# Reordering of the first-operand transposes against the residual output and the operand sums in the second half of the w_o stage, ahead of the two MLP stages

A Trainium2 kernel in Tile, reviewed for correctness before it was run.

## The reference

~~~python
import math
import jax, jax.numpy as jnp
from jax import lax
import numpy as np
D_MODEL = 1024
BATCH = 1
SEQ = 1024
DEPTH = 1
MEM_LEN = 256
DIFF_HEADS = 8
DIFF_HEAD_DIM = 64
DIFF_V_DIM = 2 * DIFF_HEAD_DIM
DIFF_QK_WIDTH = DIFF_HEADS * 2 * DIFF_HEAD_DIM
DIFF_WIDTH = DIFF_HEADS * DIFF_V_DIM
CONV_WIDTH = D_MODEL
CONV_K = 3
MEM_HEADS = 4
MEM_HEAD_DIM = 256
MEM_WIDTH = MEM_HEADS * MEM_HEAD_DIM
N_BRANCH = 3
D_FF = 4 * D_MODEL
Q_BLOCK = 128
NORM_EPS = 1e-6
MASK_VALUE = -1e30
SPLIT_SIZES = (DIFF_QK_WIDTH, DIFF_QK_WIDTH, DIFF_WIDTH, 3 * CONV_WIDTH, MEM_WIDTH, N_BRANCH * D_MODEL)
SPLIT_POINTS = tuple(int(v) for v in np.cumsum(SPLIT_SIZES)[:-1])
PROJ_WIDTH = int(sum(SPLIT_SIZES))
kernel_name = "hybrid_diffattn_shortconv_memxattn_block"
def rms_norm(x, g):
    xf = x.astype(jnp.float32)
    y = xf * lax.rsqrt(jnp.mean(xf * xf, axis=-1, keepdims=True) + NORM_EPS)
    return (y * g.astype(jnp.float32)).astype(x.dtype)
def diff_attention(q_d, k_d, v_d, lam, q_norm_g, k_norm_g):
    B, S = q_d.shape[0], q_d.shape[1]
    q = rms_norm(q_d.reshape(B, S, DIFF_HEADS, 2, DIFF_HEAD_DIM), q_norm_g)
    q = q * jnp.asarray(DIFF_HEAD_DIM ** -0.5, q.dtype)
    k = rms_norm(k_d.reshape(B, S, DIFF_HEADS, 2, DIFF_HEAD_DIM), k_norm_g)
    v = v_d.reshape(B, S, DIFF_HEADS, DIFF_V_DIM)
    nb = S // Q_BLOCK
    q_blocks = jnp.moveaxis(q.reshape(B, nb, Q_BLOCK, DIFF_HEADS, 2, DIFF_HEAD_DIM), 1, 0)
    key_pos = jnp.arange(S)
    def one_block(args):
        q_blk, blk = args
        s = jnp.einsum('bqhcd,bkhcd->bhcqk', q_blk, k).astype(jnp.float32)
        q_pos = blk * Q_BLOCK + jnp.arange(Q_BLOCK)
        causal = key_pos[None, :] <= q_pos[:, None]
        s = jnp.where(causal, s, MASK_VALUE)
        p = jax.nn.softmax(s, axis=-1)
        a = p[:, :, 0] - lam * p[:, :, 1]
        return jnp.einsum('bhqk,bkhe->bqhe', a.astype(v.dtype), v)
    o = lax.map(one_block, (q_blocks, jnp.arange(nb)))
    return jnp.moveaxis(o, 0, 1).reshape(B, S, DIFF_HEADS, DIFF_V_DIM)
def short_gated_conv(conv_in, conv_w):
    x_c, gate_b, gate_c = jnp.split(conv_in, 3, axis=-1)
    inner = gate_c * x_c
    y = lax.conv_general_dilated(
        inner, conv_w[:, None, :], window_strides=(1,), padding=[(CONV_K - 1, 0)],
        dimension_numbers=('NWC', 'WIO', 'NWC'), feature_group_count=CONV_WIDTH)
    return gate_b * y
def memory_attention(q_m, mem_n, w_mem_kv, mq_norm_g, mk_norm_g):
    B, S = q_m.shape[0], q_m.shape[1]
    M = mem_n.shape[1]
    kv = mem_n @ w_mem_kv
    k_m, v_m = jnp.split(kv, 2, axis=-1)
    q = rms_norm(q_m.reshape(B, S, MEM_HEADS, MEM_HEAD_DIM), mq_norm_g)
    q = q * jnp.asarray(MEM_HEAD_DIM ** -0.5, q.dtype)
    k = rms_norm(k_m.reshape(B, M, MEM_HEADS, MEM_HEAD_DIM), mk_norm_g)
    v = v_m.reshape(B, M, MEM_HEADS, MEM_HEAD_DIM)
    s = jnp.einsum('bshd,bmhd->bhsm', q, k).astype(jnp.float32)
    p = jax.nn.softmax(s, axis=-1)
    o = jnp.einsum('bhsm,bmhd->bshd', p.astype(v.dtype), v)
    return o.reshape(B, S, MEM_WIDTH)
def hybrid_layer(x, mem, lam_init, norm_mix_g, norm_mem_g, w_in, b_gate, q_norm_g, k_norm_g,
                 lam_q1, lam_k1, lam_q2, lam_k2, subln_g, w_attn_o, conv_w, w_conv_o,
                 w_mem_kv, mq_norm_g, mk_norm_g, w_mem_o, w_o, norm_mlp_g, w_mlp_in, w_mlp_out):
    B, S, D = x.shape
    h = rms_norm(x, norm_mix_g)
    proj = h @ w_in
    q_d, k_d, v_d, conv_in, q_m, gate_logits = jnp.split(proj, SPLIT_POINTS, axis=-1)
    lam = (jnp.exp(jnp.sum(lam_q1.astype(jnp.float32) * lam_k1.astype(jnp.float32)))
           - jnp.exp(jnp.sum(lam_q2.astype(jnp.float32) * lam_k2.astype(jnp.float32)))
           + lam_init)
    o = diff_attention(q_d.reshape(B, S, DIFF_HEADS, -1), k_d.reshape(B, S, DIFF_HEADS, -1),
                       v_d.reshape(B, S, DIFF_HEADS, -1), lam, q_norm_g, k_norm_g)
    o = rms_norm(o, subln_g) * jnp.asarray(1.0 - lam_init, o.dtype)
    y_attn = o.reshape(B, S, DIFF_WIDTH) @ w_attn_o
    y_conv = short_gated_conv(conv_in, conv_w) @ w_conv_o
    mem_n = rms_norm(mem, norm_mem_g)
    y_mem = memory_attention(q_m, mem_n, w_mem_kv, mq_norm_g, mk_norm_g) @ w_mem_o
    g = jax.nn.sigmoid((gate_logits + b_gate).astype(jnp.float32)).astype(x.dtype)
    g = g.reshape(B, S, N_BRANCH, D)
    merged = g[:, :, 0] * y_attn + g[:, :, 1] * y_conv + g[:, :, 2] * y_mem
    x = x + merged @ w_o
    h2 = rms_norm(x, norm_mlp_g)
    x = x + jnp.square(jax.nn.relu(h2 @ w_mlp_in)) @ w_mlp_out
    return x
def setup_inputs(seed: int = 0) -> dict:
    key = jax.random.key(seed)
    ks = jax.random.split(key, 26)
    f32 = jnp.float32
    L = DEPTH
    def nrm(k, shape, scale):
        return jax.random.normal(k, shape, f32) * scale
    def gain(k, shape):
        return 1.0 + 0.05 * jax.random.normal(k, shape, f32)
    return {
        'x': nrm(ks[0], (BATCH, SEQ, D_MODEL), 1.0),
        'mem': nrm(ks[1], (BATCH, MEM_LEN, D_MODEL), 1.0),
        'norm_mix_g': gain(ks[2], (L, D_MODEL)),
        'norm_mem_g': gain(ks[3], (L, D_MODEL)),
        'w_in': nrm(ks[4], (L, D_MODEL, PROJ_WIDTH), D_MODEL ** -0.5),
        'b_gate': nrm(ks[5], (L, N_BRANCH * D_MODEL), 0.1),
        'q_norm_g': gain(ks[6], (L, DIFF_HEAD_DIM)),
        'k_norm_g': gain(ks[7], (L, DIFF_HEAD_DIM)),
        'lam_q1': nrm(ks[8], (L, DIFF_HEAD_DIM), 0.1),
        'lam_k1': nrm(ks[9], (L, DIFF_HEAD_DIM), 0.1),
        'lam_q2': nrm(ks[10], (L, DIFF_HEAD_DIM), 0.1),
        'lam_k2': nrm(ks[11], (L, DIFF_HEAD_DIM), 0.1),
        'subln_g': gain(ks[12], (L, DIFF_V_DIM)),
        'w_attn_o': nrm(ks[13], (L, DIFF_WIDTH, D_MODEL), DIFF_WIDTH ** -0.5),
        'conv_w': nrm(ks[14], (L, CONV_K, CONV_WIDTH), CONV_K ** -0.5),
        'w_conv_o': nrm(ks[15], (L, CONV_WIDTH, D_MODEL), CONV_WIDTH ** -0.5),
        'w_mem_kv': nrm(ks[16], (L, D_MODEL, 2 * MEM_WIDTH), D_MODEL ** -0.5),
        'mq_norm_g': gain(ks[17], (L, MEM_HEAD_DIM)),
        'mk_norm_g': gain(ks[18], (L, MEM_HEAD_DIM)),
        'w_mem_o': nrm(ks[19], (L, MEM_WIDTH, D_MODEL), MEM_WIDTH ** -0.5),
        'w_o': nrm(ks[20], (L, D_MODEL, D_MODEL), D_MODEL ** -0.5),
        'norm_mlp_g': gain(ks[21], (L, D_MODEL)),
        'w_mlp_in': nrm(ks[22], (L, D_MODEL, D_FF), D_MODEL ** -0.5),
        'w_mlp_out': nrm(ks[23], (L, D_FF, D_MODEL), D_FF ** -0.5),
    }
def reference(x, mem, norm_mix_g, norm_mem_g, w_in, b_gate, q_norm_g, k_norm_g,
              lam_q1, lam_k1, lam_q2, lam_k2, subln_g, w_attn_o, conv_w, w_conv_o,
              w_mem_kv, mq_norm_g, mk_norm_g, w_mem_o, w_o, norm_mlp_g, w_mlp_in, w_mlp_out):
    for l in range(DEPTH):
        lam_init = 0.8 - 0.6 * math.exp(-0.3 * l)
        x = hybrid_layer(x, mem, lam_init, norm_mix_g[l], norm_mem_g[l], w_in[l], b_gate[l],
                         q_norm_g[l], k_norm_g[l], lam_q1[l], lam_k1[l], lam_q2[l], lam_k2[l],
                         subln_g[l], w_attn_o[l], conv_w[l], w_conv_o[l], w_mem_kv[l],
                         mq_norm_g[l], mk_norm_g[l], w_mem_o[l], w_o[l], norm_mlp_g[l],
                         w_mlp_in[l], w_mlp_out[l])
    return x
_drawn_inputs = setup_inputs
def setup_inputs(seed=0):
    import zlib
    import numpy as np
    out = dict(_drawn_inputs(seed))
    spreads = {}
    factors = {'norm_mem_g': 8.0,
     'k_norm_g': 2.818,
     'lam_k1': 24.24,
     'lam_q2': 8.0,
     'subln_g': 12.867,
     'mq_norm_g': 8.0,
     'mk_norm_g': 8.0,
     'norm_mlp_g': 3.69}
    for name, (base, spread) in spreads.items():
        noise = np.random.default_rng([zlib.crc32(name.encode()), seed]).standard_normal(out[name].shape)
        drawn = base * np.exp(spread * noise) if base else spread * noise
        out[name] = __import__('jax').numpy.asarray(drawn.astype(out[name].dtype))
    for name, factor in factors.items():
        out[name] = (out[name] * factor).astype(out[name].dtype)
    return out
~~~

## The kernel before

This version deadlocked:

~~~text
DeadlockException: Deadlock detected!
Tile w1_16236 (needed by I-16237, InstTensorCopy from kernel.py::701) is waiting for a slot of tag 'wop' of pool 'xp' (bufs=3); all of that tag's slots are held by w1_16077, w1_16156, w1_16171.
Tile xn_15522 (needed by I-16131, InstActivation from kernel.py::748) is waiting for a slot of tag 'c' of pool 'xp' (bufs=7); all of that tag's slots are held by xn_15515, xn_15516, xn_15517, xn_15518, xn_15519, xn_15520, xn_15521.
Tile w1raw_16366 (needed by I-16367, InstDMACopy from kernel.py::65) is waiting for a slot of tag 'wraw' of pool 'xp' (bufs=4); all of that tag's slots are held by w1raw_16154, w1raw_16169, w1raw_16234, w1raw_16301.
If the tiles on a line above must be live at the same time, raise bufs= for their tag or give some of them another tag.
  line 997, in kernel: with _tile.TileContext(nc, schedule_with_timeline_sim=True) as tc:
~~~

Parts that the change does not touch are left out, as marked.

~~~python
import math
from contextlib import ExitStack
import concourse.bass as bass
import concourse.tile as tile
from concourse import mybir
from concourse.masks import make_identity
from concourse._compat import with_exitstack
F32 = mybir.dt.float32
F32R = mybir.dt.float32r
BF16 = mybir.dt.bfloat16
AF = mybir.ActivationFunctionType
ALU = mybir.AluOpType
AX = mybir.AxisListType
PSUM = bass.MemoryType.PSUM
DRAM = bass.MemoryType.DRAM
P = 128
D = 1024
S = 1024
NT = S // P
KT = D // P
HEADS = 8
HD = 64
MEM = 256
MH = 4
MHD = 256
DFF = 4096
EPS = 1e-6
MASK = -1e30
BIG = 3.0e38
LAM_INIT = 0.8 - 0.6 * math.exp(-0.3 * 0)
# ... lines 31 to 34 left out
SLOTS = {"s": 22, "m": 8, "fw": 4}
# ... lines 36 to 38 left out
def tile_hybrid_block(ctx: ExitStack, tc: tile.TileContext, x, mem, norm_mix_g, norm_mem_g, w_in, b_gate,
# ... lines 40 to 42 left out
    V, A, G = nc.vector, nc.scalar, nc.gpsimd
    def after(ins, prev):
        kind = mybir.DependencyInfo(mybir.DependencyClass.NoSync, mybir.DependencyReason.DATA)
        tc.add_manual_dep(ins.ins, prev.ins.name, kind, reason="order")
# ... lines 47 to 71 left out
    const = ctx.enter_context(tc.tile_pool(name="const", bufs=1))
    dram = ctx.enter_context(tc.tile_pool(name="dram", bufs=1, space=DRAM))
    sm = ctx.enter_context(tc.tile_pool(name="sm", bufs=1))
    old = ctx.enter_context(ExitStack())
    pool = old.enter_context(tc.tile_pool(name="pool", bufs=1))
    psum = old.enter_context(tc.tile_pool(name="psum", bufs=2, space=PSUM))
    def slot(name, dtype=F32R, shape=(P, S), tag="s"):
        return pool.tile(list(shape), dtype, tag=tag, bufs=SLOTS[tag], name=name)
    def rowt(name, dtype=F32):
        return pool.tile([P, S], dtype, tag="e", bufs=3, name=name)
    def rawt(name, shape=(P, S)):
        return pool.tile(list(shape), F32, tag="raw", bufs=3, name=name)
    def whs(name):
        return pool.tile([P, 384], F32R, tag="wh", bufs=18, name=name)
    def small(tag, shape, dtype=F32, bufs=2):
        return pool.tile(list(shape), dtype, tag=tag, bufs=bufs, name=tag)
    def ps_mm(n=512):
        return psum.tile([P, n], F32, tag="mm", name="ps_mm")
    def ps_sc(n=S):
        return psum.tile([P, n], F32, tag="sc", name="ps_sc")
    def ps_tr():
        return psum.tile([P, 4, P], F32, tag="tr", name="ps_tr")
    ident = const.tile([P, P], F32, name="ident")
    make_identity(nc, ident)
    mask = const.tile([P, S], BF16, name="mask")
# ... lines 97 to 102 left out
    mhalf = const.tile([P, 4], F32, name="mhalf")
    G.memset(mhalf, -0.5)
    warm = const.tile([P, 1], F32, name="warm")
    A.activation(warm, mhalf[:, 0:1], AF.Exp)
    def col(name, src, n):
        t = const.tile([P, n], F32, name=name)
# ... lines 109 to 111 left out
    def row(name, src, n):
        t = const.tile([P, n], F32, name=name)
# ... lines 114 to 116 left out
    def rstd_of(ss, n, width, tag):
        r = sm.tile([P, width], F32, tag=tag, bufs=3, name="r")
# ... lines 119 to 190 left out
    def norm_rows(xt, g_row, step=D):
        ss = sm.tile([P, 1], F32, tag="ss1", bufs=3, name="ss")
# ... lines 193 to 202 left out
    m_dram = dram.tile([KT, P, S], F32, name="m_dram")
    c_dram = dram.tile([KT, P, S], F32, name="c_dram")
    o_dram = dram.tile([KT, P, S], F32, name="o_dram")
    z_dram = dram.tile([3, KT, P, S], F32, name="z_dram")
    NG = DFF // 512
    sw1 = [dram.tile([D // 2, DFF // 2], F32, name=f"sw1{i}") for i in range(4)]
    sw2 = [dram.tile([DFF // 2, D // 2], F32, name=f"sw2{i}") for i in range(4)]
# ... lines 210 to 235 left out
    def normed(ps):
        ss = sm.tile([P, 1], F32, tag="ss1", bufs=3, name="ss")
# ... lines 238 to 242 left out
    mg = const.tile([P, 3, 2], F32, name="mg")
# ... lines 244 to 330 left out
    gqk = const.tile([P, 4], F32, name="gqk")
# ... lines 332 to 342 left out
    ls = const.tile([P, 4], F32, name="ls")
# ... lines 344 to 347 left out
    neglam = const.tile([P, 1], F32, name="neglam")
# ... lines 349 to 353 left out
    cw = const.tile([P, 3, KT], F32, name="cw")
# ... lines 355 to 424 left out
    mg_dram = dram.tile([KT, P, S], F32, name="mg_dram")
# ... lines 426 to 489 left out
    def qkv(s):
# ... lines 491 to 506 left out
        ss = sm.tile([P, 4], F32, tag="ss4", bufs=2, name="ss4")
# ... lines 508 to 534 left out
    def scores(s):
# ... lines 536 to 539 left out
        sums = st["sums"] = sm.tile([P, 4], F32, tag="sums", bufs=4, name="sums")
        negm = sm.tile([P, 2], F32, tag="negm", bufs=2, name="negm")
# ... lines 542 to 557 left out
        ratio = sm.tile([P, 1], F32, tag="ratio", bufs=2, name="ratio")
# ... lines 559 to 578 left out
    def values(s):
# ... lines 580 to 590 left out
        ss = sm.tile([P, 1], F32, tag="ss1", bufs=3, name="ss")
# ... lines 592 to 629 left out
    for i in range(nq):
# ... lines 631 to 647 left out
        negm = sm.tile([P, 1], F32, tag="negm1", bufs=2, name="negm")
        V.tensor_reduce(out=negm, in_=sc, axis=AX.X, op=ALU.max, negate=True)
        sums = sm.tile([P, 2], F32, tag="sums1", bufs=3, name="sums")
# ... lines 651 to 682 left out
        run(stream, fill[2])
        values(s)
        if s % 3 == 1:
            run(jobs, 1)
        run(stream, fill[3])
    run(stream, 24)
    o_out(ns - 1)
    run(stream)
    run(jobs)
    x2_dram = dram.tile([NT, P, S], F32, name="x2_dram")
    old.close()
    ORDER = (1, 2, 6, 5, 7, 4, 3)
    u_dram = dram.tile([8, NG, P, 2, 512], F32, name="u_dram")
    def sub(eng, out, a, b):
        eng.tensor_tensor(out=out, in0=a, in1=b, op=ALU.subtract)
    def add(eng, out, a, b):
        eng.tensor_tensor(out=out, in0=a, in1=b, op=ALU.add)
    def split(hl, raw, eng):
        A.copy(out=hl[:, 0], in_=raw)
        sub(eng, hl[:, 1], raw, f(hl)[:, 0])
    xp = ctx.enter_context(tc.tile_pool(name="xp", bufs=1, reuse_waits="tile"))
    bp = ctx.enter_context(tc.tile_pool(name="bp", bufs=1, space=PSUM, reuse_waits="tile"))
    def banks(tag):
        return bp.tile([P, 2, 512], F32, tag=tag, bufs=2, name=tag)
    def x8(name, shape):
        return xp.tile([P, *shape], F32R, tag="x", bufs=14, name=name)
    def wpair(name, n):
        return xp.tile([P, 2, 1024 // n, n], F32R, tag="wop", bufs=3, name=name)
    def raw4(name, n):
        return xp.tile([P, 1024 // n, n], F32, tag="wraw", bufs=4, name=name)
    def blk(name, tag):
        return xp.tile([P, 2, 512], F32, tag=tag, bufs={"sn": 3, "c": 7}[tag], name=name)
    def half_blk(name):
        return xp.tile([P, 512], F32, tag="t", bufs=4, name=name)
    wo_op = [x8(f"wo{k}", (2, 1024)) for k in range(KT)]
    m_op = {}
    xn = {t: blk("xn", "c") for t in range(NT)}
    m_op[1] = [x8("mT1", (2, 2, 512)) for _ in range(2)] + [wpair("mT1", 512) for _ in range(2)]
    m_op[0] = [x8("mT0", (2, 2, 512)) for _ in range(4)]
    tq = {t: half_blk("t2") for t in range(4, NT)}
    xr = {}
    def load_m(hf, kk):
        r = raw4("mraw", 512)
        load(r, mg_dram[2 * kk:2 * kk + 2, :, hf * 512:(hf + 1) * 512].rearrange("k p n -> p k n"))
        split(m_op[hf][kk], r, V)
    def load_wo(k):
        r = raw4("woraw", 1024)
        load(r, w_o[k * P:(k + 1) * P, :].rearrange("p (o n) -> p o n", o=1))
        split(wo_op[k], r[:, 0, :], V)
    def load_x(t):
        xr[t] = blk("xr", "sn").rearrange("p h n -> p (h n)")
        load(xr[t], x[t * P:(t + 1) * P, :])
    g2_row = xp.tile([P, S], F32, tag="g2", bufs=1, name="g2_row")
    def wo_mm(ps, t, ks):
        for h in range(2):
            for k in ks:
                for a, b in ((0, 0), (0, 1), (1, 0)):
                    T.matmul(ps[:, h, :], lhsT=m_op[t // 4][k // 2][:, a, k % 2, (t % 4) * P:(t % 4 + 1) * P],
                             rhs=wo_op[k][:, b, h * 512:(h + 1) * 512], start=k == 0 and a + b == 0,
                             stop=k == KT - 1 and a == 1, skip_group_check=True)
    def wo_out(t, ps):
        x2 = xr.pop(t)
        V.tensor_tensor(out=x2, in0=ps.rearrange("p h n -> p (h n)"), in1=x2, op=ALU.add)
        ss = sm.tile([P, 1], F32, tag="ss1", bufs=3, name="ss")
        xf = xn[t].rearrange("p h n -> p (h n)")
        A.activation(xf, x2, AF.Square, accum_out=ss)
        r = rstd_of(ss, D, 1, "r1")
        V.scalar_tensor_tensor(out=xf, in0=x2, scalar=r, in1=g2_row, op0=ALU.mult, op1=ALU.mult)
        G.dma_start(x2_dram[t], x2)
    w1v = w_mlp_in.rearrange("(h k p) (c g n) -> h c g p k n", h=2, k=4, p=P, c=2, n=256)
    seq1 = [(0, 1), (0, 2), (1, 1), (1, 2)]
    for g in range(NG):
        seq1 += [(g, 6), (g, 5), (g, 7)]
        for i, last in ((1, 4), (2, 3)):
            if 1 <= g < NG - 1:
                seq1.append((g + 1, i))
            seq1.append((g, last))
    R1, W1 = {}, {}
    def load1(n):
        if n < len(seq1):
            g, i = seq1[n]
            r = R1[n] = raw4("w1raw", 256)
            if i in (1, 2, 4):
                h, c = {1: (0, 0), 2: (1, 0), 4: (1, 1)}[i]
                load(r, w1v[h, c, g])
            else:
                load(r, sw1[{5: 0, 7: 1, 6: 2, 3: 3}[i]].rearrange("(k p) (g n) -> g p k n", p=P, n=256)[g])
    def split1(n):
        if n < len(seq1):
            t = W1[n] = wpair("w1", 256)
            split(t, R1.pop(n), V)
    X = {}
    def alloc_x(*ks):
        for i in ks:
            X[i] = [x8(f"x{i}{c}", (4, 512)) for c in "hl"]
    def put(i, t, src):
        hi, lo = (z[:, :, (t % 4) * P:(t % 4 + 1) * P] for z in X[i])
        if i in (4, 5):
            A.activation(hi, src, AF.Copy, scale=-1.0)
            V.scalar_tensor_tensor(out=lo, in0=src, scalar=-1.0, in1=f(hi), op0=ALU.mult, op1=ALU.subtract)
        else:
            A.copy(out=hi, in_=src)
            sub(V, lo, src, f(hi))
    def tps(a, b, key):
        tp = banks(key).rearrange("p h (k n) -> p h k n", k=4)
        for h, src in enumerate((a, b)):
            if src is not None:
                for k in range(4):
                    T.transpose(tp[:, h, k, :], src[:, k * P:(k + 1) * P], ident)
        return tp
    def first_half(t):
        tp = tps(xn[t][:, 0], xn[t][:, 1], "X" if t % 2 else "Z")
        put(1, t, tp[:, 0])
        put(2, t, tp[:, 1])
    def second_sums(t):
        ra, rb, n2 = xn[t - 4], xn[t], tq[t]
        sub(G, ra[:, 0], rb[:, 0], ra[:, 0])
        sub(V, rb[:, 0], rb[:, 1], rb[:, 0])
        sub(G, n2, ra[:, 0], rb[:, 1])
        add(G, ra[:, 1], ra[:, 1], n2)
    def second_half(t):
        ra, rb, n2 = xn.pop(t - 4), xn.pop(t), tq.pop(t)
        for (i, a), (j, b) in (((3, rb[:, 1]), (7, rb[:, 0])), ((6, n2), (5, ra[:, 0])), ((4, ra[:, 1]), (0, None))):
            tp = tps(a, b, "Z")
            put(i, t, tp[:, 0])
            if j:
                put(j, t, tp[:, 1])
    B = {}
    def out1(g, name, src, addend=None, sign=1):
        t = B[g, name] = blk(name, "c")
        if addend is None:
            A.activation(t, src, AF.Relu, scale=float(sign))
            V.tensor_tensor(out=t, in0=t, in1=t, op=ALU.mult)
        else:
            add(V, t, src, addend)
            V.scalar_tensor_tensor(out=t, in0=t, scalar=0.0, in1=t, op0=ALU.max if sign > 0 else ALU.min,
                                   op1=ALU.mult)
    def put_u(i, g, t):
        G.dma_start(u_dram[i, g], t)
    ps1 = {}
    def up(n):
        g, i = seq1[n]
        key = "X" if i in (1, 6, 7, 4) else "Z"
        if i in (1, 2, 5):
            ps1[g, key] = banks(key)
        ps = ps1[g, key]
        w = W1.pop(n)
        for j in range(2):
            for k in range(4):
                for q, (a, b) in enumerate(((0, 0), (0, 1), (1, 0))):
                    T.matmul(ps[:, j, :], lhsT=w[:, a, k, j * P:(j + 1) * P], rhs=X[i][b][:, k, :],
                             start=i in (1, 2, 5) and k == 0 and q == 0, stop=k == 3 and q == 2,
                             skip_group_check=True)
        if i in (1, 6, 7):
            s = B[g, "s", i] = blk("snap", "sn")
            A.copy(out=s, in_=ps)
        if i == 2:
            out1(g, "c11", ps, B.pop((g, "s", 1)))
            put_u(1, g, B[g, "c11"])
        if i == 7:
            out1(g, "c22", ps1[g, "Z"], B.pop((g, "s", 7)), -1)
            put_u(4, g, B[g, "c22"])
        if i == 4:
            out1(g, "c21", ps, sign=-1)
            put_u(2, g, B[g, "c21"])
        if i == 3:
            out1(g, "c12", ps, B.pop((g, "s", 6)))
            c11, c12, c21, c22 = (B.pop((g, c)) for c in ("c11", "c12", "c21", "c22"))
            sub(V, c22, c22, c12)
            sub(V, c12, c11, c12)
            V.scalar_tensor_tensor(out=c11, in0=c22, scalar=-1.0, in1=c11, op0=ALU.mult, op1=ALU.subtract)
            V.scalar_tensor_tensor(out=c21, in0=c21, scalar=-1.0, in1=c11, op0=ALU.mult, op1=ALU.subtract)
            for k, t in ((5, c22), (7, c12), (6, c11), (3, c21)):
                put_u(k, g, t)
    load_m(0, 0)
    load_wo(0)
    load_wo(1)
    for k in range(2, KT, 2):
        load_m(0, k // 2)
        load_wo(k)
        load_wo(k + 1)
        if k == 2:
            load(g2_row, norm_mlp_g[0].unsqueeze(0).broadcast_to([P, D]))
        if k >= 4:
            for t in range(k - 4, k - 2):
                load_x(t)
    pss = [banks("XZ"[t % 2]) for t in range(4)]
    for k in range(KT - 2):
        for t in range(4):
            wo_mm(pss[t], t, (k,))
    for kk in range(4):
        load_m(1, kk)
    for t in range(4):
        wo_mm(pss[t], t, (KT - 2, KT - 1))
        wo_out(t, pss[t])
        load_x(t + 4)
    alloc_x(1, 2)
    for t in range(4, NT):
        ps = banks("XZ"[t % 2])
        wo_mm(ps, t, range(KT))
        wo_out(t, ps)
        second_sums(t)
        first_half(t - 4)
        load1(t - 4)
        if t >= 6:
            split1(t - 6)
    alloc_x(6, 5, 7, 4, 3)
    for n in range(len(seq1)):
        load1(n + 4)
        split1(n + 2)
        up(n)
        if n < 4:
            second_half(4 + n)
    w2v = w_mlp_out.rearrange("(h g j p) (d n) -> h d g p j n", h=2, j=2, p=P, d=2)
    seq2 = [(i, g) for i in ORDER for g in range(NG)]
    R2, O2 = {}, {}
    def load2(n):
        if n < len(seq2):
            i, g = seq2[n]
            u, w = blk("uraw", "c"), raw4("w2raw", 512)
            R2[n] = u, w
            load(u, u_dram[i, g])
            if i in (1, 2, 3):
                h, d = {1: (0, 0), 2: (1, 0), 3: (1, 1)}[i]
                load(w, w2v[h, d, g])
            else:
                load(w, sw2[{5: 0, 7: 1, 6: 2, 4: 3}[i]].rearrange("(g j p) n -> g p j n", j=2, p=P)[g])
    def split2(n):
        if n < len(seq2):
            u, w = R2.pop(n)
            O2[n] = x8("u", (2, 2, 512)), x8("w2", (2, 2, 512))
            split(O2[n][0], u, V)
            split(O2[n][1], w, V)
    xq = {}
    def load_xr(th, d):
        for jj in range(2):
            t = xq[th, d, jj] = blk("xq", "sn")
            load(t, x2_dram[th * 4 + 2 * jj:th * 4 + 2 * jj + 2, :, d * 512:(d + 1) * 512].rearrange("t p n -> p t n"))
    def put_out(th, d, jj, t, js=(0, 1)):
        for j in js:
            r = (th * 4 + 2 * jj + j) * P
            nc.sync.dma_start(out[r:r + P, d * 512:(d + 1) * 512], t[:, j, :])
    ps2, sn = {}, {}
    with tc.high_priority(offset=400):
        for n in range(3):
            load2(n)
        split2(0)
        split2(1)
    for n, (i, g) in enumerate(seq2):
        load2(n + 3)
        split2(n + 2)
        key = "X" if i in (1, 6, 7, 4) else "Z"
        if g == 0 and i in (1, 2, 5):
            ps2[key] = [banks(key) for _ in range(2)]
        ps = ps2[key]
        u, w = O2.pop(n)
        for m in range(4):
            for k in range(2):
                for q, (a, b) in enumerate(((0, 0), (0, 1), (1, 0))):
                    T.matmul(ps[m // 2][:, m % 2, :], lhsT=u[:, a, k, m * P:(m + 1) * P], rhs=w[:, b, k, :],
                             start=i in (1, 2, 5) and g == 0 and k == 0 and q == 0,
                             stop=g == NG - 1 and k == 1 and q == 2, skip_group_check=True)
            if i == 3 and g == NG - 1:
                t = sn[6][m // 2]
                sub(V, t[:, m % 2, :], t[:, m % 2, :], ps[m // 2][:, m % 2, :])
                put_out(0, 1, m // 2, t, (m % 2,))
        if g < NG - 1:
            continue
        if i in (1, 6, 7):
            sn[i] = []
            load_xr(*{1: (0, 0), 6: (0, 1), 7: (1, 1)}[i])
            for jj in range(2):
                t = blk("snap2", "sn")
                A.copy(out=t, in_=ps[jj])
                sn[i].append(t)
                xr = xq.pop((*{1: (0, 0), 6: (0, 1), 7: (1, 1)}[i], jj))
                if i == 1:
                    add(G, t, t, xr)
                else:
                    sub(V if i == 7 else G, t, xr, t)
        if i in (2, 7):
            k, th, d = (1, 0, 0) if i == 2 else (7, 1, 1)
            for jj in range(2):
                t = sn[k][jj]
                if i == 2:
                    add(V, t, ps2["Z"][jj], t)
                else:
                    sub(V, t, t, ps2["Z"][jj])
                put_out(th, d, jj, t)
        if i == 4:
            load_xr(1, 0)
            for jj in range(2):
                t = xq.pop((1, 0, jj))
                add(V, t, ps[jj], t)
                put_out(1, 0, jj, t)
_INS = ["x", "mem", "norm_mix_g", "norm_mem_g", "w_in", "b_gate", "q_norm_g", "k_norm_g", "lam_q1", "lam_k1",
        "lam_q2", "lam_k2", "subln_g", "w_attn_o", "conv_w", "w_conv_o", "w_mem_kv", "mq_norm_g", "mk_norm_g",
        "w_mem_o", "w_o", "norm_mlp_g", "w_mlp_in", "w_mlp_out"]
_OUTS = [((1, 1024, 1024), "float32")]
def kernel(**inputs):
    import numpy as _np
    import concourse.bacc as _bacc
    import concourse.tile as _tile
    from concourse import mybir as _mybir
    from concourse.bass_utils import run_bass_kernel_spmd as _run
    nc = _bacc.Bacc("TRN2", target_bir_lowering=False, num_devices=1)
    arrays, args = {}, []
    for name in _INS:
        a = _np.ascontiguousarray(inputs[name])
        arrays[f"in_{name}_dram"] = a
        args.append(nc.dram_tensor(f"in_{name}_dram", a.shape, _mybir.dt.from_np(a.dtype), kind="ExternalInput").ap())
    for i, (shape, dtype) in enumerate(_OUTS):
        dt = _mybir.dt.from_np(_np.dtype(dtype))
        args.append(nc.dram_tensor(f"out_{i}_dram", shape, dt, kind="ExternalOutput").ap())
    with _tile.TileContext(nc, schedule_with_timeline_sim=True) as tc:
        tile_hybrid_block(tc, *args)
    r = _run(nc, [arrays], core_ids=[0])
    got = tuple(r.results[0][f"out_{i}_dram"] for i in range(len(_OUTS)))
    return got[0]
~~~

## The change

The loop over t = 4..7 finishes the w_o product, normalises the rows and prepares Strassen-Winograd operands for the MLP. The change issues `first_half(t - 4)` straight after the w_o matmuls, so the plain quadrants of `xn[t - 4]` are transposed before `second_sums(t)` overwrites them. Operand 1 then no longer depends on `xn[7]`. `up(0)` and `second_half(4)` can run and free the "c" slot that `xn[7]` waits for.

~~~diff
--- before.py
+++ after.py
@@ -879,11 +879,11 @@
     alloc_x(1, 2)
     for t in range(4, NT):
         ps = banks("XZ"[t % 2])
         wo_mm(ps, t, range(KT))
+        first_half(t - 4)
         wo_out(t, ps)
         second_sums(t)
-        first_half(t - 4)
         load1(t - 4)
         if t >= 6:
             split1(t - 6)
     alloc_x(6, 5, 7, 4, 3)
~~~

## The check

The check is the build for the chip, then a run in the instruction-level simulator with its race detector on. The run must end, and the outputs must be finite and agree with the reference within bounds. The ways it can end:

A. it passes
B. a data race: two accesses to the same memory (SBUF, PSUM or DRAM) that nothing orders, a PSUM bank conflict among them
C. a semaphore race: a wait that different increments can meet, or an increment or clear that is not ordered with a wait and can change what the wait sees
D. deadlock or hang: instructions wait on each other for ever, whether the build finds the cycle, the simulator stops, or the run times out
E. NaN or inf turns up in an output or on the way
F. wrong values: finite, but they differ from the reference by more than the check allows
G. a read of memory that was never written or still holds another tile's data, or an access out of bounds
H. the build refuses the kernel: no space, an operand or instruction that the hardware rules do not allow, or a check of the builder such as low-precision accumulation
I. the chip stops the program with an error

## The review, before the run

**The reported cycle.** `xn` has eight tiles on seven "c" slots, so `xn[7]` needs an earlier one released, and the first to be released are `xn[4]` and `xn[0]`, in `second_half(4)`.

Before, `first_half(3)` read `xn[3]` after `second_sums(7)` had written it from `xn[7]`. `up(0)` needs all four column blocks of `X[1]`, so it waited on `xn[7]`. The report fits PE work kept in code order, with `second_half(4)` behind `up(0)`; the body of `T` is not shown.

Now `first_half(3)` needs only `xn[3]`, and the chain runs through:
- `up(0)` runs, then `second_half(4)` frees `xn[0]` and `xn[4]`. `xn[7]` takes one slot and `c11` of g=0 takes the other.
- Its Z banks can take the slot of `ps` of t=7, which `wo_out(7)`'s first add releases without `xn[7]`.
- The ten tiles of `X[6,5,7,4,3]` take the slots of eight `wo_op` and two `mT1` tiles, free after `wo_mm(7)`.

The move also corrects values. `sub(G, ra[:, 0], rb[:, 0], ra[:, 0])` overwrites `xn[t-4]`, and operands 1 and 2 need it unmodified. Tile orders the later write behind the transposes.

**MLP-in stage, safe by count.**
- "wop": W1[n], W1[n+1] and W1[n+2] are live, three of three.
- "wraw": the load lead of two over the split fits four.
- "c": at most five output tiles are live after the `xn` tiles go.
- "sn": snap (g,6) is held to (g,3), plus a short-lived (g,7) and (g+1,1), so three of three.
- PSUM: X and Z have two tiles each, two banks per tile. That is eight banks, all that the Trainium skill's "PSUM — Partial Sum Buffer" gives per partition.

**MLP-out stage, "sn" with `bufs` 3.** `load_xr` and `snap2` both draw from this tag, and the order is `ORDER = (1, 2, 6, 5, 7, 4, 3)`.
- i=1: xq0, xq1 and snap0 fill three slots. `add(G, t, t, xr)` frees xq0 for snap1. i=2 then releases both snaps. Safe.
- i=6: the same pattern, ending with the two tiles of `sn[6]` live. Their next use is `t = sn[6][m // 2]` under `if i == 3 and g == NG - 1`, so they stay held through i=5, 7 and 4.
- i=7: one slot is left. `load_xr(1, 1)` writes xq0 into it, and xq1 has none. The first `snap2` tile, which comes after xq1 in the tag, has none either.

Ignoring order within the tag does not help. `sub(V if i == 7 else G, t, xr, t)` needs one xq and one snap live together, which is two slots where one exists.

The only other release is `sn[6]`, and that needs the i=3 products. They accumulate into the same `ps2["Z"]` tiles that i=7 must read first in `sub(V, t, t, ps2["Z"][jj])`, where `t` is the missing snap tile. The i=4 matmuls also wait for `A.copy(out=t, in_=ps[jj])` of i=7, since they accumulate into those X banks.

The cycle is: snap of i=7 → slot of `sn[6]` → i=3 subtraction → i=3 matmuls → i=7 read of Z → snap of i=7. It rests on data dependencies and a slot count, so no scheduling priority avoids it. The earlier build stopped before reaching this stage, so its message could not show it. This place deserves the least trust.

**Other checks.**
- Races: Tile generates the waits, and the moved reads are tracked.
- Operand rules: the GpSimd calls in `second_sums` and on `snap2`/xq touch SBUF only. The shown VectorE calls have at most one PSUM input.
- Start flags: each accumulation's first matmul per bank sets `start`; the transposes do not accumulate.
- Space: the change adds no tile.
- Numerics: the order of arithmetic is otherwise unchanged. No run is reached if the build stops.

Chances: A 5%, B 1%, C 1%, D 87%, E 1%, F 2%, G 1%, H 1%, I 1%.

Forecast: D.

## The result

The version deadlocked.

~~~text
DeadlockException: Deadlock detected!
Tile xq_19585 (needed by I-19586, InstDMACopy from kernel.py::65) is waiting for a slot of tag 'sn' of pool 'xp' (bufs=3); all of that tag's slots are held by snap2_19031, snap2_19034, xq_19583.
If the tiles on a line above must be live at the same time, raise bufs= for their tag or give some of them another tag.
  line 997, in kernel: with _tile.TileContext(nc, schedule_with_timeline_sim=True) as tc:
~~~

## The repair

A later version passed the same check. Against the failing version:

~~~diff
--- before.py
+++ after.py
@@ -698,20 +698,20 @@
     def add(eng, out, a, b):
         eng.tensor_tensor(out=out, in0=a, in1=b, op=ALU.add)
     def split(hl, raw, eng):
         A.copy(out=hl[:, 0], in_=raw)
         sub(eng, hl[:, 1], raw, f(hl)[:, 0])
     xp = ctx.enter_context(tc.tile_pool(name="xp", bufs=1, reuse_waits="tile"))
     bp = ctx.enter_context(tc.tile_pool(name="bp", bufs=1, space=PSUM, reuse_waits="tile"))
     def banks(tag):
         return bp.tile([P, 2, 512], F32, tag=tag, bufs=2, name=tag)
-    def x8(name, shape):
-        return xp.tile([P, *shape], F32R, tag="x", bufs=14, name=name)
+    def x8(name, shape, dtype=F32R):
+        return xp.tile([P, *shape], dtype, tag="x", bufs=14, name=name)
     def wpair(name, n):
         return xp.tile([P, 2, 1024 // n, n], F32R, tag="wop", bufs=3, name=name)
     def raw4(name, n):
         return xp.tile([P, 1024 // n, n], F32, tag="wraw", bufs=4, name=name)
     def blk(name, tag):
         return xp.tile([P, 2, 512], F32, tag=tag, bufs={"sn": 3, "c": 7}[tag], name=name)
     def half_blk(name):
         return xp.tile([P, 512], F32, tag="t", bufs=4, name=name)
     wo_op = [x8(f"wo{k}", (2, 1024)) for k in range(KT)]
@@ -909,20 +909,21 @@
                 load(w, sw2[{5: 0, 7: 1, 6: 2, 4: 3}[i]].rearrange("(g j p) n -> g p j n", j=2, p=P)[g])
     def split2(n):
         if n < len(seq2):
             u, w = R2.pop(n)
             O2[n] = x8("u", (2, 2, 512)), x8("w2", (2, 2, 512))
             split(O2[n][0], u, V)
             split(O2[n][1], w, V)
     xq = {}
     def load_xr(th, d):
+        z = x8("xq", (2, 2, 512), F32)
         for jj in range(2):
-            t = xq[th, d, jj] = blk("xq", "sn")
+            t = xq[th, d, jj] = z[:, jj]
             load(t, x2_dram[th * 4 + 2 * jj:th * 4 + 2 * jj + 2, :, d * 512:(d + 1) * 512].rearrange("t p n -> p t n"))
     def put_out(th, d, jj, t, js=(0, 1)):
         for j in js:
             r = (th * 4 + 2 * jj + j) * P
             nc.sync.dma_start(out[r:r + P, d * 512:(d + 1) * 512], t[:, j, :])
     ps2, sn = {}, {}
     with tc.high_priority(offset=400):
         for n in range(3):
             load2(n)
@@ -945,20 +946,21 @@
             if i == 3 and g == NG - 1:
                 t = sn[6][m // 2]
                 sub(V, t[:, m % 2, :], t[:, m % 2, :], ps[m // 2][:, m % 2, :])
                 put_out(0, 1, m // 2, t, (m % 2,))
         if g < NG - 1:
             continue
         if i in (1, 6, 7):
             sn[i] = []
             load_xr(*{1: (0, 0), 6: (0, 1), 7: (1, 1)}[i])
+            z = x8("snap2", (2, 2, 512), F32)
             for jj in range(2):
-                t = blk("snap2", "sn")
+                t = z[:, jj]
                 A.copy(out=t, in_=ps[jj])
                 sn[i].append(t)
                 xr = xq.pop((*{1: (0, 0), 6: (0, 1), 7: (1, 1)}[i], jj))
                 if i == 1:
                     add(G, t, t, xr)
                 else:
                     sub(V if i == 7 else G, t, xr, t)
         if i in (2, 7):
             k, th, d = (1, 0, 0) if i == 2 else (7, 1, 1)
~~~

## Which parts matter

Each of these was run through the same check:

- only the part of the repair at lines 707 to 708 (from `def x8(name, shape):`) of the failing version: deadlocked, as before
- the repair without its part at lines 918 to 919 (from `for jj in range(2):`) of the failing version: passed the check
- the repair without its part at lines 954 to 955 (from `for jj in range(2):`) of the failing version: passed the check

## Why

**The fault.** In the MLP-out stage three kinds of lines use tag "sn", which has `"sn": 3` slots in `blk`:
- `t = xq[th, d, jj] = blk("xq", "sn")`
- `t = blk("snap2", "sn")`
- the late use of operand 6's snaps, `t = sn[6][m // 2]`, under `if i == 3 and g == NG - 1`.

With `ORDER = (1, 2, 6, 5, 7, 4, 3)`, the two snaps made at the end of i=6 stay live through i=5, 7 and 4.

**Code order of holders and waiter.** The two snaps of i=6 come first, then the first xq of i=7, then the second xq of i=7, which is the waiter. The last reader of the snaps, at i=3, comes after the waiter.

The numbers in the message fit this exactly.
- After snap2_19034 come its copy (19035) and its subtraction (19036).
- Each trip of the MLP-out loop creates 34 numbers: four in `load2` (two tiles, two loads), six in `split2` (two tiles, four instructions) and 24 matmuls.
- The passes for i=5 and i=7 are 16 trips, which is 544, and i=5 adds two bank tiles, which makes 546.
- 19037 + 546 = 19583, the first xq. Its load is 19584, and the waiter is xq_19585.
- The same span from i=1 to i=6 would be six longer, because i=2 also has two adds and four stores.

**The cycle.** xq_19583 is released by `sub(V if i == 7 else G, t, xr, t)`, which needs a snap of i=7. That snap comes after xq_19585 in the tag and would itself need a slot. The snaps of i=6 are released after the i=3 subtraction and its store, and that subtraction needs the i=3 products. Those matmuls accumulate into the Z tiles opened at i=5, which `sub(V, t, t, ps2["Z"][jj])` of i=7 must read first. There `t` is the missing snap. The message shows the waiter and the holders; the remainder of the loop is read from the code.

**The moved line.** `first_half(t - 4)` did not cause this. The MLP-out lines are the same in both versions. The earlier three-line message is gone and only this one remains.

**The repair.** The runs of parts show that moving either kind of tile to tag "x" is enough.
- The `dtype` parameter of `x8` alone still deadlocks. It changes no tile and only lets the other two parts ask for F32.
- With only the snaps moved, the tiles this stage puts in "sn" are the xq tiles, two for each `load_xr`, and none of them is held until i=3.
- With only the xq tiles moved, i=6's two snaps leave one slot for i=7's two. This passed. By the code, the first snap can be finished and stored before the second is written, as neither its Z subtraction nor its store needs the second.
- Both moves together are more than the check needs.

The new pairs are (2, 2, 512), the size of the other "x" tiles. By count, taken in code order, the last stage needs six operand tiles at a time, plus three pairs at i=7, so nine of 14. This is a cure rather than a silenced check, since the cycle loses its slot edge and the full check passed.

**Raising `bufs`.** One more slot would not do, by count: two old snaps and two xq tiles fill four, and the first new snap still has none. Five would be needed. This was not run, and whether space allows it is not shown.

## On a chip

The build stops inside `TileContext`, so no program reaches a chip. If these same waits were emitted they could never be met, and the kernel would hang there too; this rests on the code's dependencies and on the Trainium skill's "Debugging Trainium Hangs", which names unsatisfiable waits as a usual cause. No chip run is shown.

## The review in hindsight

The review was right on letter and place. The deciding step was counting tag "sn" over the whole `ORDER` instead of stopping at the changed loop: `sn[6]` holds two of three slots through i=7, so "`load_xr(1, 1)` writes xq0 into it, and xq1 has none". The message names exactly that waiter and those holders.

It then tested whether order within the tag was to blame, and showed that the i=7 subtraction needs an xq and a snap together. That fits the runs in which moving either kind to another tag passed: after each move no instruction needs two tiles of "sn" together, and moving the snaps takes `sn[6]` out of the tag as well.

Its walk through the earlier cycle agrees with the new message, which no longer lists "wop", "c" or "wraw". It gave no slot count that would suffice, which would have shown that four is still too few.

## What to carry to other kernels

When a change removes one deadlock, count the slots of every later stage as well: here the next message came from lines the change had not touched. For each tag, list the tiles that stay live across several loop passes, subtract them from `bufs`, and check that what is left holds, in the order of first writes, every tile up to the last one that must be written before any of them can be released. Counting the two tiles that one instruction needs together is not enough: here it would allow four slots, where xq0, xq1 and the first snap need three beside the two old snaps. A long-lived tile sharing a tag with a load and its partner is the pattern to look for, and moving either the xq tiles or the snap2 tiles to a tag with free slots was enough here.
